# A change to a kernel

A Trainium2 kernel in Tile. Each change is traced through the code before it is run; then its result is given, and at the end why.

## The inputs

From the reference program:

~~~python
D_MODEL = 1024
BATCH = 1
SEQ = 256
DEPTH = 2
N_MIXERS = 2
N_MOBA_LAYERS = (DEPTH + 1) // 2
N_DIFF_LAYERS = DEPTH // 2
MOBA_HEAD_DIM = 64
MOBA_HEADS = D_MODEL // MOBA_HEAD_DIM
MOBA_BLOCK = 256
MOBA_TOPK = 3
MOBA_Q_CHUNK = 16
DIFF_HEAD_DIM = 64
DIFF_HEADS = D_MODEL // (2 * DIFF_HEAD_DIM)
DIFF_Q_BLOCK = 128
D_FF = 4 * D_MODEL
ROPE_THETA = 500000.0
MOBA_ROT = MOBA_HEAD_DIM // 4
DIFF_ROT = DIFF_HEAD_DIM // 4
DEEPNORM_ALPHA = (2.0 * DEPTH) ** 0.25
DEEPNORM_BETA = (8.0 * DEPTH) ** -0.25
LN_EPS = 1e-5
SUBLN_EPS = 1e-5
ADA_SCALE = 0.1
NEG_INF = -1e30
kernel_name = "moba_diffattn_deepnorm_adaln_hybrid"
_drawn_inputs = setup_inputs
def setup_inputs(seed: int = 0) -> dict:
    key = jax.random.key(seed)
    ks = jax.random.split(key, 20)
    D = D_MODEL
    nrm = lambda k, shape: jax.random.normal(k, shape, dtype=jnp.float32)
    in_col_scale = jnp.concatenate([jnp.ones((2 * D,), jnp.float32),
                                    jnp.full((D,), DEEPNORM_BETA, jnp.float32)])
    return {
        "x": nrm(ks[0], (BATCH, SEQ, D)),
        "c": nrm(ks[1], (BATCH, D)),
        "moba_w_in": nrm(ks[2], (N_MOBA_LAYERS, D, 3 * D)) * D ** -0.5 * in_col_scale,
        "moba_w_out": nrm(ks[3], (N_MOBA_LAYERS, D, D)) * D ** -0.5 * DEEPNORM_BETA,
        "diff_w_in": nrm(ks[4], (N_DIFF_LAYERS, D, 3 * D)) * D ** -0.5 * in_col_scale,
        "diff_w_out": nrm(ks[5], (N_DIFF_LAYERS, D, D)) * D ** -0.5 * DEEPNORM_BETA,
        "diff_lam_q1": nrm(ks[6], (N_DIFF_LAYERS, DIFF_HEAD_DIM)) * 0.1,
        "diff_lam_k1": nrm(ks[7], (N_DIFF_LAYERS, DIFF_HEAD_DIM)) * 0.1,
        "diff_lam_q2": nrm(ks[8], (N_DIFF_LAYERS, DIFF_HEAD_DIM)) * 0.1,
        "diff_lam_k2": nrm(ks[9], (N_DIFF_LAYERS, DIFF_HEAD_DIM)) * 0.1,
        "diff_subln_g": 1.0 + 0.02 * nrm(ks[10], (N_DIFF_LAYERS, 2 * DIFF_HEAD_DIM)),
        "ada_w": nrm(ks[11], (DEPTH, D, 6 * D)) * D ** -0.5 * ADA_SCALE,
        "ada_b": 0.02 * nrm(ks[12], (DEPTH, 6 * D)),
        "ln_g": 1.0 + 0.02 * nrm(ks[13], (DEPTH, 2, D)),
        "ln_b": 0.02 * nrm(ks[14], (DEPTH, 2, D)),
        "mlp_w_up": nrm(ks[15], (DEPTH, D, D_FF)) * D ** -0.5,
        "mlp_w_down": nrm(ks[16], (DEPTH, D_FF, D)) * D_FF ** -0.5 * DEEPNORM_BETA,
    }
def setup_inputs(seed=0):
    import zlib
    import numpy as np
    out = dict(_drawn_inputs(seed))
    spreads = {}
    factors = {'diff_lam_q1': 200.0, 'diff_lam_k1': 3.524, 'diff_lam_k2': 200.0, 'diff_subln_g': 22.343}
    for name, (base, spread) in spreads.items():
        noise = np.random.default_rng([zlib.crc32(name.encode()), seed]).standard_normal(out[name].shape)
        drawn = base * np.exp(spread * noise) if base else spread * noise
        out[name] = __import__('jax').numpy.asarray(drawn.astype(out[name].dtype))
    for name, factor in factors.items():
        out[name] = (out[name] * factor).astype(out[name].dtype)
    return out
~~~

## The kernel

This version passes the check below.

~~~python
import math
from collections import deque
from contextlib import ExitStack, nullcontext
import concourse.bass as bass
import concourse.tile as tile
from concourse import mybir
from concourse._compat import with_exitstack
F32 = mybir.dt.float32
F32R = mybir.dt.float32r
AF = mybir.ActivationFunctionType
ALU = mybir.AluOpType
AX = mybir.AxisListType
P = 128
D = 1024
S = 256
KC = D // P
FF = 4 * D
HD = 64
ROT = 16
HALF = ROT // 2
DEPTH = 2
ALPHA = (2.0 * DEPTH) ** 0.25
EPS = 1e-5
ISQ = HD ** -0.5
LAMBDA_INIT = 0.8 - 0.6 * math.exp(-0.3 * 1)
NJ = FF // 512
LAST = 768
PROGRAM = (
    """
    L0 V00 V10 Q00 T00 Q10 T10 Q01 T01 Q11 T11 S0 V01 f2 S1 f1 P0 S2 V11 f5 P1 F0 S3 P2 Q02 T02 f4 S4
    Q12 T12 f2 F1 f2 P3 S5 F2 Q03 T03 f4 P4 F3 S6 Q13 T13 f4 P5 F4 O00 P6 S7 F5 B0 P7 F6 F7 O01 C00 O10
    O11 C10 U00 U01 X00 U10 U11 X01 f1 X10 D00 f1 X11 Y2 f4 D10 f1 D01 f1 D11 Y3 f3 D02 f1 D12 Y4 f3 D03 f1
    D13 Y5 f3 D04 f1 D14 Y6 f3 D05 f1 D15 Y7 f2 D06 D07 B1 C01 D16 D17 C11
    """,
    """
    L1 V00 Q00 T00 S0 V10 Q10 T10 Q01 T01 S1 S2 P0 Q11 V01 P2 P1 T11 S3 F0 f2 F1 V11 f2 P3 F2 Q02 T02 f2
    S4 F3 Q12 T12 f2 S5 Q03 T03 Q13 f2 P4 S6 T13 f1 F4 P6 f1 P5 S7 B0 F5 O00 F6 P7 O01 F7 C00 O10 O11
    C10 U00 U01 X00 U10 X01 U11 X10 D00 f1 X11 Y2 f4 D10 f1 D01 f1 D11 Y3 f3 D02 f1 D12 Y4 f3 D03 f1
    D13 Y5 f3 D04 f1 D14 Y6 f3 D05 f1 D15 Y7 f2 D06 D07 B1 C01 E C11
    """,
)
def _schedule():
    for part in PROGRAM:
        for t in part.split():
            yield (t[0],) + tuple(int(d) for d in t[1:])
SHIFT1, SCALE1, GATE1, SHIFT2, SCALE2, GATE2 = range(6)
C_ID, C_ONE, C_MASK, C_ROPE = 0, 128, 256, 512
C_W = 576
@with_exitstack
def tile_trunk(ctx: ExitStack, tc: tile.TileContext, x, c, moba_w_in, moba_w_out, diff_w_in, diff_w_out,
               lam_q1, lam_k1, lam_q2, lam_k2, subln_g, ada_wt, ada_b, ln_g, ln_b, w_up, w_down, cst, out):
    nc = tc.nc
    vec, act, pe, pool_e, sp = nc.vector, nc.scalar, nc.tensor, nc.gpsimd, nc.sync
    cpool = ctx.enter_context(tc.tile_pool(name="const", bufs=1))
    wp = ctx.enter_context(tc.tile_pool(name="wp", bufs=1))
    ap_ = ctx.enter_context(tc.tile_pool(name="acts", bufs=1))
    small = ctx.enter_context(tc.tile_pool(name="small", bufs=1))
    psp = ctx.enter_context(tc.tile_pool(name="ps", bufs=1, space=bass.MemoryType.PSUM))
    NB = {"mm": 2, "sc": 2, "tp": 2, "ac": 2}
    def psum(tag):
        return psp.tile([P, 512], F32, tag=tag, name=tag, bufs=NB[tag])
    cpool.tile([P, 96], F32, name="pad")
    cs = cpool.tile([P, 640], F32, name="cs")
    ident, ones = cs[:, C_ID:C_ID + P], cs[:, C_ONE:C_ONE + P]
    sbc = cpool.tile([P, D], F32, name="sbc")
    t1 = ap_.tile([P, P], F32, tag="nat", name="t1", bufs=3)
    t2 = ap_.tile([P, P], F32, tag="nat", name="t2", bufs=3)
    ccol = small.tile([P, 2, KC], F32, tag="ccol", name="ccol", bufs=1)
    sp.dma_start(out=ccol[:, 0, :], in_=c.rearrange("o (p k) -> p (o k)", k=KC))
    sp.dma_start(out=ident, in_=cst[:, C_ID:C_ID + P])
    sp.dma_start(out=t1[0:96, :], in_=ada_b.rearrange("l (j p) -> (l j) p", p=P))
    nhalf = small.tile([P, 1], F32, name="nhalf")
    pool_e.memset(nhalf, -0.5)
    act.activation(out=ccol[:, 1, :], in_=ccol[:, 0, :], func=AF.Exp, scale=-1.0)
    vec.tensor_scalar(out=ccol[:, 1, :], in0=ccol[:, 1, :], scalar1=1.0, scalar2=None, op0=ALU.add)
    vec.reciprocal(out=ccol[:, 1, :], in_=ccol[:, 1, :])
    vec.tensor_tensor(out=ccol[:, 1, :], in0=ccol[:, 1, :], in1=ccol[:, 0, :], op=ALU.mult)
    def bcast_cols(dst, col):
        for h in range(2):
            ps = psum("tp")
            for k in range(4):
                pe.transpose(out=ps[:, k * P:(k + 1) * P], in_=col[:, h * 4 + k:h * 4 + k + 1].to_broadcast([P, P]),
                             identity=ident)
            act.copy(out=dst[:, h * 512:(h + 1) * 512], in_=ps)
    bcast_cols(sbc, ccol[:, 1, :])
    xt = []
    for b in range(2):
        xb = ap_.tile([P, D], F32, tag="x", name="x", bufs=3)
        xt.append(xb)
    def split_piece(raw_ap, n=1024):
        hi = wp.tile([P, 1024], F32R, tag="hi", name="hi", bufs=8)
        lo = wp.tile([P, 1024], F32R, tag="lo", name="lo", bufs=8)
        act.copy(out=hi[:, :n], in_=raw_ap)
        vec.tensor_tensor(out=lo[:, :n], in0=raw_ap, in1=hi[:, :n], op=ALU.subtract)
        return hi, lo
    def raw_tile():
        return wp.tile([P, 2048], F32, tag="raw", name="raw", bufs=3)
    def load_cols(w, segs):
        ops = []
        for r in range(2):
            raw = raw_tile()
            r3 = raw.rearrange("p (k n) -> p k n", n=512)
            o = 0
            for c0, n in segs:
                sp.dma_start(out=r3[:, :, o:o + n],
                             in_=w[r * 512:(r + 1) * 512, c0:c0 + n].rearrange("(k p) n -> p k n", p=P))
                o += n
            for q in range(2):
                hi, lo = split_piece(raw[:, q * 1024:(q + 1) * 1024])
                for k in range(2):
                    ops.append((hi[:, k * 512:(k + 1) * 512], lo[:, k * 512:(k + 1) * 512]))
        return ops
    def load_rows(w, r0):
        ops = []
        for r in range(2):
            raw = raw_tile()
            sp.dma_start(out=raw.rearrange("p (k n) -> p k n", n=1024),
                         in_=w[r0 + r * 256:r0 + (r + 1) * 256, :].rearrange("(k p) n -> p k n", p=P))
            for q in range(2):
                ops.append(split_piece(raw[:, q * 1024:(q + 1) * 1024]))
        return ops
    def mm3(dst, lhs, rhs, start, stop):
        (xh, xl), (wh, wl) = lhs, rhs
        pe.matmul(dst, lhsT=xh, rhs=wh, start=start, stop=False)
        pe.matmul(dst, lhsT=xh, rhs=wl, start=False, stop=False)
        pe.matmul(dst, lhsT=xl, rhs=wh, start=False, stop=stop)
    def dense(dst, lhs, rhs):
        n = len(lhs)
        for k in range(n):
            mm3(dst, lhs[k], rhs[k], k == 0, k == n - 1)
    def dense2(dsts, lhs, rows, start, stop):
        n = len(lhs)
        for k in range(n):
            xh, xl = lhs[k]
            wh, wl = rows[k]
            for i, (a, w) in enumerate(((xh, wh), (xh, wl), (xl, wh))):
                for h in range(2):
                    pe.matmul(dsts[h], lhsT=a, rhs=w[:, h * 512:(h + 1) * 512],
                              start=start and k == 0 and i == 0, stop=stop and k == n - 1 and i == 2)
    cols = {}
    tabT = cpool.tile([P, P], F32, name="tabT")
    tabT2 = cpool.tile([P, P], F32, name="tabT2")
    def adab_cols(l, v):
        o = (l * 6 + v) * KC
        return tabT[:, o:o + KC]
    def lng_cols(l, i):
        o = 96 + (l * 2 + i) * KC
        return tabT[:, o:o + KC]
    def lnb_cols(l, i):
        o = (l * 2 + i) * KC
        return tabT2[:, o:o + KC]
    filler = deque()
    def fill(n=1):
        for _ in range(n):
            if filler:
                filler.popleft()()
    def ada_rows(l, v, j, dst, tag, bufs):
        aw = ap_.tile([P, D], F32, tag=tag, name="aw", bufs=bufs)
        r0 = v * D + j * P
        sp.dma_start(out=aw, in_=ada_wt[l, r0:r0 + P, :])
        vec.tensor_tensor_reduce(out=aw, in0=aw, in1=sbc, scale=1.0, scalar=adab_cols(l, v)[:, j:j + 1],
                                 op0=ALU.mult, op1=ALU.add, accum_out=dst)
    def queue_vector(l, v):
        cl = small.tile([P, KC], F32, name=f"col{l}{v}")
        def step(j):
            return lambda: ada_rows(l, v, j, cl[:, j:j + 1], "aw", 2)
        def fin():
            if v in (SCALE1, GATE1, SCALE2, GATE2):
                vec.tensor_scalar(out=cl, in0=cl, scalar1=1.0, scalar2=None, op0=ALU.add)
            cols[l, v] = cl
        for j in range(KC):
            filler.append(step(j))
        filler.append(fin)
    def need(key):
        while key not in cols:
            fill()
    def affine_cols(l, first, prev):
        sc, sh = (l, SCALE1 if first else SCALE2), (l, SHIFT1 if first else SHIFT2)
        need(sc)
        need(sh)
        A = small.tile([P, KC], F32, name=f"A{l}{int(first)}")
        B = small.tile([P, KC], F32, name=f"B{l}{int(first)}")
        vec.tensor_tensor(out=A, in0=cols[sc], in1=lng_cols(*prev), op=ALU.mult)
        vec.tensor_tensor(out=B, in0=cols[sc], in1=lnb_cols(*prev), op=ALU.mult)
        vec.tensor_tensor(out=B, in0=B, in1=cols[sh], op=ALU.add)
        return A, B
    def act_tiles():
        return [ap_.tile([P, 4, 4 * P], F32R, tag="hT", name="hT", bufs=2) for _ in range(2)]
    def split_tiles():
        return [ap_.tile([P, 4, 2 * P], F32R, tag="sT" + c_, name="sT" + c_, bufs=2) for c_ in "hl"]
    def halves(t, b):
        return t[:, :, b * P:(b + 1) * P], t[:, :, (2 + b) * P:(3 + b) * P]
    def as_ops(pairs):
        return [(h[:, k, :], l[:, k, :]) for h, l in pairs for k in range(4)]
    def block_ops(tiles, b):
        return as_ops([halves(t, b) for t in tiles])
    def split_ops(pair, b):
        return as_ops([tuple(t[:, :, b * P:(b + 1) * P] for t in pair)])
    def load_bcast(src):
        t = ap_.tile([P, D], F32, tag="bc", name="bc", bufs=3)
        sp.dma_start(out=t, in_=src.to_broadcast([P, D]))
        return t
    def rsqrt_eps(dst, src):
        pool_e.tensor_scalar(out=dst, in0=src, scalar1=EPS, scalar2=None, op0=ALU.add)
        pool_e.tensor_tensor(out=dst, in0=dst, in1=nhalf.to_broadcast(list(src.shape)), op=ALU.pow)
    def layer_norm(b, accs, gate, parts=None):
        z = ap_.tile([P, D], F32, tag="x", name="z", bufs=3)
        mv = small.tile([P, 2], F32, tag="bna", name="bna", bufs=2)
        rs = small.tile([P, 1], F32, tag="rs", name="rs", bufs=2)
        hs = [slice(h * 512, (h + 1) * 512) for h in range(2)]
        for cs_ in ([hs] if parts is None else [[slice(*p)] for p in parts]):
            for c_ in cs_:
                a0 = c_.start % 512
                vec.tensor_tensor(out=z[:, c_], in0=accs[c_.start // 512][:, a0:a0 + c_.stop - c_.start],
                                  in1=gate[:, c_], op=ALU.mult)
            for c_ in cs_:
                vec.scalar_tensor_tensor(out=z[:, c_], in0=xt[b][:, c_], scalar=ALPHA, in1=z[:, c_],
                                         op0=ALU.mult, op1=ALU.add)
            if parts is None:
                w = 512
            else:
                w = 256
            if c_.start == 0 or parts is None:
                st = small.tile([P, D // w, 6], F32, tag="bns", name="bns", bufs=2)
            for c_ in cs_:
                for q in range(c_.start // w, c_.stop // w):
                    vec.bn_stats(out=st[:, q, :], in_=z[:, q * w:(q + 1) * w])
        vec.bn_aggr(out=mv, in_=st)
        rsqrt_eps(rs, mv[:, 1:2])
        if parts is not None:
            return z, mv, rs
        nm = small.tile([P, 1], F32, tag="nm", name="nm", bufs=2)
        vec.tensor_scalar(out=z[:, hs[0]], in0=z[:, hs[0]], scalar1=mv[:, 0:1], scalar2=rs,
                          op0=ALU.subtract, op1=ALU.mult)
        vec.scalar_tensor_tensor(out=nm, in0=mv[:, 0:1], scalar=-1.0, in1=rs, op0=ALU.mult, op1=ALU.mult)
        act.activation(out=z[:, hs[1]], in_=z[:, hs[1]], func=AF.Identity, scale=rs, bias=nm)
        return z
    def modulate(b, z, A, B, tiles):
        for h in range(2):
            hi, lo = halves(tiles[h], b)
            ps = psum("tp")
            full = ap_.tile([P, 512], F32, tag="full", name="full", bufs=2)
            for k in range(4):
                pe.transpose(out=ps[:, k * P:(k + 1) * P], in_=z[:, (h * 4 + k) * P:(h * 4 + k + 1) * P], identity=ident)
            for k in range(4):
                j = h * 4 + k
                ks = slice(k * P, (k + 1) * P)
                act.activation(out=full[:, ks], in_=ps[:, ks], func=AF.Identity, scale=A[:, j:j + 1],
                               bias=B[:, j:j + 1])
            f3 = full.rearrange("p (k t) -> p k t", t=P)
            act.copy(out=hi, in_=f3)
            vec.tensor_tensor(out=lo, in0=f3, in1=hi, op=ALU.subtract)
    def close_last(accs, rest, gate, gb, bb):
        z = ap_.tile([P, D], F32, tag="x", name="z", bufs=3)
        more = ap_.tile([P, D - LAST], F32, tag="rtmp2", name="more", bufs=1)
        mv = small.tile([P, 2], F32, tag="bna", name="bna", bufs=2)
        rs = small.tile([P, 1], F32, tag="rs", name="rs", bufs=2)
        q = D - LAST
        st = small.tile([P, D // q, 6], F32, tag="bns", name="bns", bufs=2)
        def stats(c0, c1):
            for i in range(c0 // q, c1 // q):
                vec.bn_stats(out=st[:, i, :], in_=z[:, i * q:(i + 1) * q])
        for h in range(2):
            c_ = slice(h * 512, (h + 1) * 512)
            vec.tensor_tensor(out=z[:, c_], in0=accs[h], in1=gate[:, c_], op=ALU.mult)
            vec.scalar_tensor_tensor(out=z[:, c_], in0=xt[1][:, c_], scalar=ALPHA, in1=z[:, c_],
                                     op0=ALU.mult, op1=ALU.add)
            stats(h * 512, 512 if h == 0 else LAST)
        vec.tensor_tensor(out=more, in0=rest, in1=gate[:, LAST:], op=ALU.mult)
        vec.tensor_tensor(out=z[:, LAST:], in0=z[:, LAST:], in1=more, op=ALU.add)
        stats(LAST, D)
        vec.bn_aggr(out=mv, in_=st)
        vec.tensor_scalar(out=rs, in0=mv[:, 1:2], scalar1=EPS, scalar2=None, op0=ALU.add)
        pool_e.tensor_tensor(out=rs, in0=rs, in1=nhalf, op=ALU.pow)
        for c0, c1 in ((0, 512), (512, D)):
            vec.scalar_tensor_tensor(out=z[:, c0:c1], in0=z[:, c0:c1], scalar=mv[:, 0:1], in1=gb[:, c0:c1],
                                     op0=ALU.subtract, op1=ALU.mult)
        for c0, c1 in ((0, 512), (512, LAST), (LAST, D)):
            vec.scalar_tensor_tensor(out=z[:, c0:c1], in0=z[:, c0:c1], scalar=rs, in1=bb[:, c0:c1],
                                     op0=ALU.mult, op1=ALU.add)
            sp.dma_start(out=out[0, P:2 * P, c0:c1], in_=z[:, c0:c1])
    def residual(b, z, gb, bb):
        vec.tensor_tensor(out=z, in0=z, in1=gb, op=ALU.mult)
        vec.tensor_tensor(out=z, in0=z, in1=bb, op=ALU.add)
        xt[b] = z
    NG = 4
    qk, vn, oT, qk_nat = {}, {}, {}, {}
    def v_cols(g2):
        return [(2 * D + g2 * 512, 512)]
    def qk_cols(g):
        return [(g * 256, 256), (D + g * 256, 256)]
    def rope_qk(b, g, ps):
        nat = ap_.tile([P, 512], F32, tag="nat", name="nat", bufs=3)
        tmp = ap_.tile([P, 8, ROT], F32, tag="rtmp", name="rtmp", bufs=2)
        p3 = ps.rearrange("p (h d) -> p h d", d=HD)
        n3 = nat.rearrange("p (h d) -> p h d", d=HD)
        o = C_ROPE + b * 32
        cc = cs[:, None, o:o + 16].to_broadcast([P, 8, 16])
        ns = cs[:, None, o + 16:o + 24].to_broadcast([P, 8, 8])
        sn = cs[:, None, o + 24:o + 32].to_broadcast([P, 8, 8])
        act.copy(out=n3[:, :, ROT:], in_=p3[:, :, ROT:])
        vec.tensor_tensor(out=n3[:, :, 0:ROT], in0=p3[:, :, 0:ROT], in1=cc, op=ALU.mult)
        vec.tensor_tensor(out=tmp[:, :, 0:HALF], in0=p3[:, :, HALF:ROT], in1=ns, op=ALU.mult)
        vec.tensor_tensor(out=tmp[:, :, HALF:ROT], in0=p3[:, :, 0:HALF], in1=sn, op=ALU.mult)
        vec.tensor_tensor(out=n3[:, :, 0:ROT], in0=n3[:, :, 0:ROT], in1=tmp, op=ALU.add)
        qk_nat[b, g] = nat
    def transpose_qk(b, g):
        nat = qk_nat.pop((b, g))
        tp = psum("tp")
        for i in range(4):
            pe.transpose(out=tp[:, i * P:(i + 1) * P], in_=nat[:, i * P:(i + 1) * P], identity=ident)
        t = ap_.tile([P, 4, P], F32, tag="qkT", name="qkT", bufs=5)
        act.copy(out=t.rearrange("p a t -> p (a t)"), in_=tp)
        qk[b, g] = t
    def evict_v(b, g2, ps):
        t = ap_.tile([P, 512], F32, tag="v", name="v", bufs=4)
        act.copy(out=t, in_=ps)
        vn[b, g2] = t
    def softmax(b, sc, sums, scol_i):
        n = P * (b + 1)
        mk = cs[:, C_MASK + P:C_MASK + 2 * P] if b == 0 else cs[:, C_MASK:C_MASK + 2 * P]
        mx = small.tile([P, 1], F32, tag="mx", name="mx", bufs=8)
        vec.tensor_tensor_reduce(out=sc, in0=sc, in1=mk, scale=-ISQ, scalar=3.0e38, op0=ALU.add, op1=ALU.min,
                                 accum_out=mx)
        pt = ap_.tile([P, 256], F32, tag="p", name="p", bufs=8)
        act.activation(out=pt[:, :n], in_=sc, func=AF.Exp, bias=mx, scale=-1.0,
                       accum_out=sums[:, scol_i:scol_i + 1])
        return pt
    def probs_T(b, mats):
        jobs = [(m, kb) for m in range(len(mats)) for kb in range(b + 1)]
        res = [[] for _ in mats]
        for i in range(0, len(jobs), 4):
            tp = psum("tp")
            t = ap_.tile([P, 512], F32, tag="pT", name="pT", bufs=2)
            grp = jobs[i:i + 4]
            for s_, (m, kb) in enumerate(grp):
                pe.transpose(out=tp[:, s_ * P:(s_ + 1) * P], in_=mats[m][:, kb * P:(kb + 1) * P], identity=ident)
            n = len(grp) * P
            act.copy(out=t[:, :n], in_=tp[:, :n])
            for s_, (m, kb) in enumerate(grp):
                res[m].append(t[:, s_ * P:(s_ + 1) * P])
        return res
    def scores(b, g):
        n = P * (b + 1)
        bank = [psum("sc"), psum("sc")]
        r = {}
        for i in range(2):
            for kb in range(b + 1):
                for cpt in (1, 0):
                    rows = slice(cpt * 64, (cpt + 1) * 64)
                    r[i, cpt] = bank[cpt][:, i * n:(i + 1) * n]
                    first = i == kb == 0 and cpt == 1
                    with nullcontext() if first else tc.high_priority():
                        mm = pe.matmul(r[i, cpt][:, kb * P:(kb + 1) * P], lhsT=qk[b, g][rows, i, :],
                                       rhs=qk[kb, g][rows, 2 + i, :], start=True, stop=True)
                        if not first:
                            tc.keep_in_program_order(mm)
        return r
    probs = {}
    def attend_scores(kind, b, g):
        n = P * (b + 1)
        sc = scores(b, g)
        if kind == 0:
            sums = small.tile([P, 4], F32, tag="sums", name="sums", bufs=3)
            ps_ = [softmax(b, sc[i, cpt], sums, 2 * i + cpt) for i in range(2) for cpt in range(2)]
            vec.reciprocal(out=sums, in_=sums)
            probs[b, g] = ps_, sums
        else:
            ws = []
            for i in range(2):
                sums = small.tile([P, 2], F32, tag="sums2", name="sums2", bufs=4)
                p1 = softmax(b, sc[i, 0], sums, 0)
                p2 = softmax(b, sc[i, 1], sums, 1)
                vec.reciprocal(out=sums, in_=sums)
                vec.tensor_tensor(out=sums[:, 1:2], in0=sums[:, 1:2], in1=nlam, op=ALU.mult)
                act.activation(out=p2[:, :n], in_=p2[:, :n], func=AF.Copy, scale=sums[:, 1:2])
                vec.scalar_tensor_tensor(out=p1[:, :n], in0=p1[:, :n], scalar=sums[:, 0:1], in1=p2[:, :n],
                                         op0=ALU.mult, op1=ALU.add)
                ws.append(p1)
            probs[b, g] = ws, None
    def attend_values(kind, b, g):
        ps_, sums = probs.pop((b, g))
        op = psum("ac" if g < 2 else "mm")
        w = HD if kind == 0 else P
        v0 = (g % 2) * 256
        for m in range(0, len(ps_), 2):
            pT = probs_T(b, ps_[m:m + 2])
            for i in range(2):
                h = slice((m + i) * w, (m + i + 1) * w)
                for kb in range(b + 1):
                    pe.matmul(op[:, h], lhsT=pT[i][kb], rhs=vn[kb, g // 2][:, v0 + h.start:v0 + h.stop],
                              start=kb == 0, stop=kb == b)
        on = ap_.tile([P, 256], F32, tag="on", name="on", bufs=2)
        if kind == 1:
            sums = small.tile([P, 2], F32, tag="ss", name="ss", bufs=2)
            sq = ap_.tile([P, 256], F32, tag="nat", name="sq", bufs=3)
            for i in range(2):
                h = slice(i * P, (i + 1) * P)
                act.activation(out=sq[:, h], in_=op[:, h], func=AF.Square, scale=P ** -0.5,
                               accum_out=sums[:, i:i + 1])
            rsqrt_eps(sums, sums)
        vec.tensor_tensor(out=on.rearrange("p (h d) -> p h d", d=w),
                          in0=op[:, 0:256].rearrange("p (h d) -> p h d", d=w),
                          in1=sums[:, :, None].to_broadcast([P, 256 // w, w]), op=ALU.mult)
        return kind, b, g, on
    def attend_finish(kind, b, g, on):
        tp = psum("tp")
        for i in range(2):
            pe.transpose(out=tp[:, i * P:(i + 1) * P], in_=on[:, i * P:(i + 1) * P], identity=ident)
        if g // 2 not in oT:
            oT[g // 2] = split_tiles()
        hi, lo = (t[:, (g % 2) * 2:(g % 2) * 2 + 2, b * P:(b + 1) * P] for t in oT[g // 2])
        t3 = tp[:, 0:256].rearrange("p (k t) -> p k t", t=P)
        if kind == 0:
            act.copy(out=hi, in_=t3)
            vec.tensor_tensor(out=lo, in0=t3, in1=hi, op=ALU.subtract)
        else:
            act.activation(out=hi, in_=t3, func=AF.Copy, scale=sgcol)
            vec.scalar_tensor_tensor(out=lo, in0=t3, scalar=sgcol, in1=hi.bitcast(F32),
                                     op0=ALU.mult, op1=ALU.subtract)
    hT0 = act_tiles()
    kacc = [[psum(t) for t in ("mm", "sc", "ac")] for _ in range(2)]
    def first_operand(j):
        ab = small.tile([P, 2], F32, tag="ab0", name="ab0", bufs=3)
        ada_rows(0, SCALE1, j, ab[:, 0:1], "bc", 3)
        ada_rows(0, SHIFT1, j, ab[:, 1:2], "aw", 2)
        vec.tensor_scalar(out=ab[:, 0:1], in0=ab[:, 0:1], scalar1=1.0, scalar2=None, op0=ALU.add)
        def load_x(cols):
            for b in range(2):
                sp.dma_start(out=xt[b][:, cols], in_=x[0, b * P:(b + 1) * P, cols])
        if j == 0:
            load_x(slice(0, 256))
        raw = raw_tile()
        wr = moba_w_in[0][j * P:(j + 1) * P, :]
        sp.dma_start(out=raw[:, 0:512], in_=wr[:, 2 * D:2 * D + 512])
        for s_ in range(2):
            sp.dma_start(out=raw[:, 512:1536].rearrange("p (g s n) -> p s g n", g=2, s=2)[:, s_],
                         in_=wr[:, s_ * D:s_ * D + 512].rearrange("p (g n) -> p g n", n=256))
        if j == 1:
            load_x(slice(256, D))
        tp = psum("tp")
        for b in range(2):
            pe.transpose(out=tp[:, b * P:(b + 1) * P], in_=xt[b][:, j * P:(j + 1) * P], identity=ident)
        full = ap_.tile([P, 512], F32, tag="full", name="full", bufs=2)
        act.activation(out=full[:, :256], in_=tp[:, :256], func=AF.Identity, scale=ab[:, 0:1], bias=ab[:, 1:2])
        for b in range(2):
            hi, lo = halves(hT0[j // 4], b)
            act.copy(out=hi[:, j % 4, :], in_=full[:, b * P:(b + 1) * P])
            vec.tensor_tensor(out=lo[:, j % 4, :], in0=full[:, b * P:(b + 1) * P], in1=hi[:, j % 4, :], op=ALU.subtract)
        h1, l1 = split_piece(raw[:, 0:1024])
        h2, l2 = split_piece(raw[:, 1024:1536], 512)
        return [(h1[:, 0:512], l1[:, 0:512]), (h1[:, 512:1024], l1[:, 512:1024]), (h2[:, 0:512], l2[:, 0:512])]
    def first_products(j, ws):
        for b in range(2):
            hi, lo = halves(hT0[j // 4], b)
            for s_ in range(3):
                mm3(kacc[b][s_], (hi[:, j % 4, :], lo[:, j % 4, :]), ws[s_], j == 0, j == KC - 1)
    sp.dma_start(out=t1[96:128, :], in_=ln_g.rearrange("l i (j p) -> (l i j) p", p=P))
    tps = psum("tp")
    pe.transpose(out=tps[:, 0:P], in_=t1, identity=ident)
    vec.tensor_copy(out=tabT, in_=tps[:, 0:P])
    ws = first_operand(0)
    for j in range(KC):
        wn = first_operand(j + 1) if j + 1 < KC else None
        first_products(j, ws)
        ws = wn
    sp.dma_start(out=cs[:, P:C_W], in_=cst[:, P:])
    sp.dma_start(out=t2[0:32, :], in_=ln_b.rearrange("l i (j p) -> (l i j) p", p=P))
    sp.dma_start(out=t2[32:33, :], in_=subln_g)
    tps = psum("tp")
    pe.transpose(out=tps[:, 0:33], in_=t2[0:33, :], identity=ident[0:33, 0:33])
    vec.tensor_copy(out=tabT2[:, 0:33], in_=tps[:, 0:33])
    sgcol = small.tile([P, 1], F32, name="sgcol")
    vec.tensor_scalar(out=sgcol, in0=tabT2[:, 32:33], scalar1=1.0 - LAMBDA_INIT, scalar2=None, op0=ALU.mult)
    lrow = small.tile([1, 4, HD], F32, name="lrow")
    for i, r in enumerate((lam_q1, lam_q2, lam_k1, lam_k2)):
        sp.dma_start(out=lrow[:, i, :], in_=r)
    lprod = small.tile([1, 2, HD], F32, name="lprod")
    ldot = small.tile([1, 2], F32, name="ldot")
    vec.tensor_tensor(out=lprod, in0=lrow[:, 0:2, :], in1=lrow[:, 2:4, :], op=ALU.mult)
    vec.reduce_sum(out=ldot, in_=lprod, axis=AX.X)
    act.activation(out=ldot, in_=ldot, func=AF.Exp)
    vec.tensor_tensor(out=ldot[:, 0:1], in0=ldot[:, 1:2], in1=ldot[:, 0:1], op=ALU.subtract)
    vec.tensor_scalar(out=ldot[:, 0:1], in0=ldot[:, 0:1], scalar1=-LAMBDA_INIT, scalar2=None, op0=ALU.add)
    nlam = small.tile([P, 1], F32, name="nlam")
    tps = psum("tp")
    pe.matmul(tps[:, 0:1], lhsT=ones[0:1, :], rhs=ldot[:, 0:1], start=True, stop=True)
    vec.tensor_copy(out=nlam, in_=tps[:, 0:1])
    for key in ((0, GATE1), (0, SCALE2), (0, SHIFT2), (0, GATE2), (1, SCALE1), (1, SHIFT1),
                (1, GATE1), (1, SCALE2), (1, SHIFT2), (1, GATE2)):
        queue_vector(*key)
    def unit(w, hT):
        ps = psum("mm")
        dense(ps, hT, w)
        return ps
    def out_proj(dsts, g2, b, rows):
        dense2(dsts, split_ops(oT[g2], b), rows, g2 == 0, g2 == 1)
    def boundary(l, i):
        gate = (l, GATE1 if i == 0 else GATE2)
        need(gate)
        g = ap_.tile([P, D], F32, tag="bc", name="gate", bufs=3)
        bcast_cols(g, cols[gate])
        nl, first = (l, False) if i == 0 else (l + 1, True)
        A, B = affine_cols(nl, first, (l, i)) if nl < DEPTH else (None, None)
        gb = load_bcast(ln_g[l, i:i + 1, :])
        bb = load_bcast(ln_b[l, i:i + 1, :])
        return A, B, g, gb, bb
    def close(l, i, b, accs, bd, tiles):
        A, B, gate, gb, bb = bd
        if A is None:
            parts = ((0, 512), (512, 1024))
            z, mv, rs = layer_norm(b, accs, gate, parts)
            for c0, c1 in parts:
                vec.scalar_tensor_tensor(out=z[:, c0:c1], in0=z[:, c0:c1], scalar=mv[:, 0:1], in1=gb[:, c0:c1],
                                         op0=ALU.subtract, op1=ALU.mult)
            for c0, c1 in parts:
                vec.scalar_tensor_tensor(out=z[:, c0:c1], in0=z[:, c0:c1], scalar=rs, in1=bb[:, c0:c1],
                                         op0=ALU.mult, op1=ALU.add)
                sp.dma_start(out=out[0, b * P:(b + 1) * P, c0:c1], in_=z[:, c0:c1])
            return
        z = layer_norm(b, accs, gate)
        modulate(b, z, A, B, tiles)
        filler.appendleft(lambda: residual(b, z, gb, bb))
    def run(program, st):
        for op, *a in program:
            steps[op](st, *a)
    def step_load(st, key, loader):
        if key not in st:
            st[key] = loader()
        return st[key]
    def step_v(st, b, g2):
        l = st["l"]
        if l == 0 and g2 == 0:
            ps = kacc[b][0]
        else:
            w = step_load(st, ("wv", l, g2), lambda: load_cols(w_ins[l], v_cols(g2)))
            ps = unit(w, block_ops(st["x"], b))
        evict_v(b, g2, ps)
    def step_qk(st, b, g):
        l = st["l"]
        if l == 0 and g < 2:
            ps = kacc[b][1 + g]
        else:
            w = step_load(st, ("wqk", l, g), lambda: load_cols(w_ins[l], qk_cols(g)))
            ps = unit(w, block_ops(st["x"], b))
        rope_qk(b, g, ps)
    def step_bound(st, i):
        st["bd"] = boundary(st["l"], i)
    def step_out(st, b, g2):
        l = st["l"]
        rows = step_load(st, ("wo", l, g2), lambda: load_rows(w_outs[l], g2 * 512))
        acc = step_load(st, ("oacc", l, b), lambda: [psum(("ac", "sc")[b]) for _ in range(2)])
        out_proj(acc, g2, b, rows)
        if b == 1:
            del oT[g2]
    def step_close(st, b, i):
        l = st["l"]
        if b == 0:
            st["x"] = act_tiles() if st["bd"][0] is not None else None
        if "rest" in st:
            close_last(st["dacc", l, b], st["rest"], *st["bd"][2:])
            return
        close(l, i, b, st["oacc" if i == 0 else "dacc", l, b], st["bd"], st["x"])
    def step_up(st, b, j):
        l = st["l"]
        w = step_load(st, ("wu", l, j), lambda: load_cols(w_up[l], [(j * 512, 512)]))
        ps = psum("mm")
        dense(ps, block_ops(st["x"], b), w)
        r = ap_.tile([P, 512], F32, tag="nat", name="nat", bufs=3)
        act.activation(out=r, in_=ps, func=AF.Relu)
        act.activation(out=r, in_=r, func=AF.Square)
        st["r", b, j] = r
    def step_up_T(st, b, j):
        r = st.pop(("r", b, j))
        tp = psum("tp")
        for k in range(4):
            pe.transpose(out=tp[:, k * P:(k + 1) * P], in_=r[:, k * P:(k + 1) * P], identity=ident)
        hi, lo = (t[:, :, b * P:(b + 1) * P] for t in step_load(st, ("s", j), split_tiles))
        t3 = tp.rearrange("p (k t) -> p k t", t=P)
        act.copy(out=hi, in_=t3)
        vec.tensor_tensor(out=lo, in0=t3, in1=hi, op=ALU.subtract)
    def step_up_both(st, j):
        l = st["l"]
        w = step_load(st, ("wu", l, j), lambda: load_cols(w_up[l], [(j * 512, 512)]))
        x3 = [t[:, k, :] for t in st["x"] for k in range(4)]
        hi, lo = step_load(st, ("s", j), split_tiles)
        for pr, tag in enumerate(("mm", "tp")):
            pss = [psum(tag) for _ in range(2)]
            cols_ = [slice((2 * pr + i) * P, (2 * pr + i + 1) * P) for i in range(2)]
            for k in range(KC):
                def rounded(first, last):
                    for ps, c_ in zip(pss, cols_):
                        pe.matmul(ps, lhsT=w[k][0][:, c_], rhs=x3[k], start=first, stop=last)
                if k == 0:
                    rounded(True, False)
                for ps, c_ in zip(pss, cols_):
                    pe.matmul(ps[:, 0:S], lhsT=w[k][1][:, c_], rhs=x3[k][:, 0:S], start=False, stop=False)
                if k > 0:
                    rounded(False, k == KC - 1)
            r = ap_.tile([P, 512], F32, tag="nat", name="nat", bufs=3)
            for i, ps in enumerate(pss):
                act.copy(out=r[:, i * S:(i + 1) * S], in_=ps[:, S:2 * S])
                vec.tensor_tensor(out=r[:, i * S:(i + 1) * S], in0=ps[:, 0:S], in1=r[:, i * S:(i + 1) * S], op=ALU.add)
            act.activation(out=r, in_=r, func=AF.Relu)
            act.activation(out=r, in_=r, func=AF.Square)
            r3 = r.rearrange("p (k t) -> p k t", t=S)
            ks = slice(2 * pr, 2 * pr + 2)
            act.copy(out=hi[:, ks, :], in_=r3)
            vec.tensor_tensor(out=lo[:, ks, :], in0=r3, in1=hi[:, ks, :], op=ALU.subtract)
    def step_down(st, b, j):
        l = st["l"]
        w = step_load(st, ("wd", l, j), lambda: load_rows(w_down[l], j * 512))
        acc = step_load(st, ("dacc", l, b), lambda: [psum(("ac", "sc")[b]) for _ in range(2)])
        dense2(acc, split_ops(st["s", j], b), w, j == 0, j == NJ - 1)
        if b == 1:
            del st["s", j]
    def step_down_last(st):
        l = st["l"]
        rest = psum("mm")[:, 0:D - LAST]
        for c0, c1 in ((0, 512), (512, LAST), (LAST, D)):
            dst = rest if c0 == LAST else st["dacc", l, 1][c0 // 512][:, c0 % 512:c0 % 512 + c1 - c0]
            for j in (NJ - 2, NJ - 1):
                lhs = split_ops(st["s", j], 1)
                w = step_load(st, ("wd", l, j), lambda: load_rows(w_down[l], j * 512))
                for k in range(4):
                    mm3(dst, lhs[k], tuple(t[:, c0:c1] for t in w[k]), c0 == LAST and j == NJ - 2 and k == 0,
                        j == NJ - 1 and k == 3)
        st["rest"] = rest
    w_ins, w_outs = (moba_w_in[0], diff_w_in[0]), (moba_w_out[0], diff_w_out[0])
    seq = [(b, g) for g in range(NG) for b in range(2)]
    on_tiles = {}
    steps = {
        "f": lambda st, n: fill(n),
        "V": step_v, "Q": step_qk, "T": lambda st, b, g: transpose_qk(b, g),
        "S": lambda st, n: attend_scores(st["l"], *seq[n]),
        "P": lambda st, n: on_tiles.__setitem__(n, attend_values(st["l"], *seq[n])),
        "F": lambda st, n: attend_finish(*on_tiles.pop(n)),
        "B": step_bound, "O": step_out, "C": step_close,
        "U": step_up, "X": step_up_T, "Y": step_up_both, "D": step_down, "E": step_down_last,
        "L": lambda st, l: st.__setitem__("l", l),
    }
    st = {"x": hT0}
    run(_schedule(), st)
_INS = ["x", "c", "moba_w_in", "moba_w_out", "diff_w_in", "diff_w_out", "diff_lam_q1", "diff_lam_k1",
        "diff_lam_q2", "diff_lam_k2", "diff_subln_g", "ada_w", "ada_b", "ln_g", "ln_b", "mlp_w_up", "mlp_w_down"]
_OUTS = [((1, S, D), "float32")]
def _constants():
    import numpy as np
    cst = np.zeros((P, C_W), np.float32)
    cst[:, C_ID:C_ID + P] = np.eye(P, dtype=np.float32)
    cst[:, C_ONE:C_ONE + P] = 1.0
    q, k = np.arange(P)[:, None], np.arange(P)[None, :]
    cst[:, C_MASK + P:C_MASK + 2 * P] = np.where(k <= q, 0.0, -1e30)
    inv = np.float32(500000.0) ** (-np.arange(0, ROT, 2, dtype=np.float32) / np.float32(ROT))
    ang = np.arange(S, dtype=np.float32)[:, None] * inv[None, :].astype(np.float32)
    co, si = np.cos(ang), np.sin(ang)
    for b in range(2):
        t = slice(b * P, (b + 1) * P)
        cst[:, C_ROPE + b * 32:C_ROPE + (b + 1) * 32] = np.concatenate([co[t], co[t], -si[t], si[t]], axis=1)
    return cst
def kernel(**inputs):
    import numpy as _np
    import concourse.bacc as _bacc
    import concourse.tile as _tile
    from concourse import mybir as _mybir
    from concourse.bass_utils import run_bass_kernel_spmd as _run
    nc = _bacc.Bacc("TRN2", target_bir_lowering=False, num_devices=1)
    arrays, args = {}, []
    for name in _INS + ["constants"]:
        a = _constants() if name == "constants" else _np.asarray(inputs[name])
        a = _np.ascontiguousarray(a.reshape(DEPTH, P, KC, 6 * D).transpose(0, 3, 2, 1).reshape(DEPTH, 6 * D, D)
                                  if name == "ada_w" else a)
        arrays[f"in_{name}_dram"] = a
        args.append(nc.dram_tensor(f"in_{name}_dram", a.shape, _mybir.dt.from_np(a.dtype), kind="ExternalInput").ap())
    for i, (shape, dtype) in enumerate(_OUTS):
        dt = _mybir.dt.from_np(_np.dtype(dtype))
        args.append(nc.dram_tensor(f"out_{i}_dram", shape, dt, kind="ExternalOutput").ap())
    with _tile.TileContext(nc) as tc:
        tile_trunk(tc, *args)
    r = _run(nc, [arrays], core_ids=[0])
    got = tuple(r.results[0][f"out_{i}_dram"] for i in range(len(_OUTS)))
    return got[0]
~~~

## The check

Each version is built for the chip and then run in the instruction-level simulator with its race detector on. The run must end, and the outputs must be finite and agree with the reference within bounds. A version can fail by a data race, a semaphore race, a deadlock, NaN or inf, wrong values, a read of memory that it has not written, or a refusal by the build. The simulator fills memory that was never written with NaN and refuses most reads of bytes that still belong to an earlier tile. Tile gives a tile its slot at its first write; tiles of one tag take their slots in the order in which the code first writes them, while other ready work may be reordered; a deadlock over slots is found when the kernel is built.

## Change 1, to the kernel above

~~~diff
--- before.py
+++ after.py
@@ -46,6 +46,259 @@
 SHIFT1, SCALE1, GATE1, SHIFT2, SCALE2, GATE2 = range(6)
 C_ID, C_ONE, C_MASK, C_ROPE = 0, 128, 256, 512
 C_W = 576
+class SlotPool:
+    def __init__(self, pool, slots):
+        self.pool, self.slots = pool, slots
+    def tile(self, shape, dtype, tag=None, name=None, bufs=1):
+        t = self.pool.tile(shape, dtype, tag=tag or name, name=name, bufs=bufs)
+        self.slots[(t.tensor if hasattr(t, "tensor") else t).name] = (tag or name, bufs)
+        return t
+def _access(a, whole=False):
+    a = getattr(a, "bass_ap", None)
+    if a is None:
+        return None
+    t = a.tensor
+    if type(t).__name__ != "Tile":
+        return None
+    size = 1
+    for n in t.shape[1:]:
+        size *= n
+    p0, f0 = divmod(a.offset, size)
+    np_ = a.ap[0][1]
+    pm = 0
+    for q in range(p0 // 32, (p0 + np_ + 31) // 32):
+        pm |= 1 << q
+    g = max(1, size // 64)
+    free = [(s, n) for s, n in a.ap[1:] if n > 1 and s]
+    if whole:
+        free = [(1, 1 + sum(s * (n - 1) for s, n in free))]
+    offs = [f0]
+    if free and free[-1][0] == 1:
+        run = free.pop()[1]
+    else:
+        run = 1
+    for s, n in free:
+        offs = [o + s * i for o in offs for i in range(n)]
+    fm = 0
+    for o in offs:
+        lo, hi = o // g, (o + run - 1) // g
+        fm |= ((1 << (hi - lo + 1)) - 1) << lo
+    return t.name, pm, fm
+_ENG = {"DVE": 0, "Activation": 1, "Pool": 2, "SP": 3, "PE": 4}
+_LAT = (24, 24, 80, 40, 46)
+_SEM = (11, 9, 10, 0, 14)
+def _elems(a):
+    n = 1
+    for _, c in (a.ap[1:] if hasattr(a, "ap") else ()):
+        n *= c
+    return n
+def _cost(i, e, psum_names):
+    aps = [a for a in i.ins if hasattr(a, "bass_ap")]
+    def in_psum(a):
+        return getattr(a.bass_ap.tensor, "name", "") in psum_names
+    if e == 4:
+        n = _elems(aps[0])
+        if i.is_transpose:
+            return 109, 290
+        if "float32r" in str(aps[0].dtype):
+            return (227 if n > 256 else 117 if n > 128 else 109), 170 + n * 0.43
+        p = max(107, n * 0.84)
+        half = tuple(i.tile_size) != (128, 128)
+        return (p + 4 if half else 2 * p + 4), 165 + 2 * p
+    if e == 3:
+        return 470, 0
+    n = _elems(aps[0]) if aps else 1
+    ps = bool(aps) and in_psum(aps[0])
+    accum = len(i.outs) > 1
+    op = str(i.opcode)
+    if e == 0:
+        d = 152 + 1.042 * n
+        if op == "ISA":
+            d = (212 + 1.042 * n + 84) if n > 512 else (165 + 1.03 * n + 142)
+        elif op == "BNStats":
+            d = 674 if n > 300 else 412
+        elif op == "TensorScalarPtr" and len([a for a in aps if _elems(a) > 1]) < 2 and not ps:
+            d = 150 + 0.78 * n
+        return max(40, d - 82), d
+    if e == 1:
+        d = (157 if ps else 190) + 0.84 * n + (110 if op == "Activation" else 0) + (150 if accum else 0)
+        return max(40, d - 105), d
+    return 700, 700
+def plan_issue(ins, slots, psum_names, weight=None, trace=None, wait_ns=0, cost=_cost, fifo=True):
+    N = len(ins)
+    eng = [_ENG[str(i.engine).split(".")[-1]] for i in ins]
+    acc = {}
+    preds = [set() for _ in range(N)]
+    succ = [[] for _ in range(N)]
+    touch = [[] for _ in range(N)]
+    left = {}
+    first = {}
+    dmab = [0] * N
+    for k, i in enumerate(ins):
+        rd, wr = ([x for x in (_access(a, True) for a in s_) if x] for s_ in (i.ins, i.outs))
+        if eng[k] == 3:
+            o, s_ = i.outs[0], i.ins[0]
+            tot = o.ap[0][1] * _elems(o)
+            def run(a):
+                r = 1
+                for s, n in reversed(list(a.ap)):
+                    if n == 1:
+                        continue
+                    if s != r:
+                        break
+                    r *= n
+                return r
+            def runp(a):
+                r = 1
+                for s, n in reversed(list(a.ap)[1:]):
+                    if n == 1:
+                        continue
+                    if s != r:
+                        break
+                    r *= n
+                return r
+            src_t = type(s_.bass_ap.tensor).__name__ == "Tile"
+            bc = any(s == 0 and n > 1 for s, n in s_.ap)
+            r = min(runp(o) if not src_t else run(o), runp(s_) if src_t else (10 ** 9 if bc else run(s_)))
+            dmab[k] = (tot / r / 16) * (8 + r * 4 * 0.0368) * 1.03
+        for t, pm, fm in rd:
+            for j, w, p2, f2 in acc.get(t, ()):
+                if w and p2 & pm and f2 & fm:
+                    preds[k].add(j)
+        for t, pm, fm in wr:
+            keep = []
+            for x in acc.get(t, ()):
+                j, w, p2, f2 = x
+                if p2 & pm and f2 & fm:
+                    preds[k].add(j)
+                    if not (p2 & ~pm or f2 & ~fm):
+                        continue
+                keep.append(x)
+            acc[t] = keep
+        for t, pm, fm in rd:
+            acc.setdefault(t, []).append((k, 0, pm, fm))
+        for t, pm, fm in wr:
+            acc.setdefault(t, []).append((k, 1, pm, fm))
+        preds[k].discard(k)
+        for t in {x[0] for x in rd + wr}:
+            touch[k].append(t)
+            left[t] = left.get(t, 0) + 1
+            if first.setdefault(t, k) != k:
+                preds[k].add(first[t])
+    for k in range(N):
+        for j in preds[k]:
+            succ[j].append(k)
+    allocs = [[] for _ in range(N)]
+    queue = {}
+    for t, k in sorted(first.items(), key=lambda x: x[1]):
+        allocs[k].append(t)
+        queue.setdefault(slots[t][0], []).append(t)
+    freeat = {}
+    for t, (tag, n) in slots.items():
+        freeat.setdefault(tag, [0.0] * n)
+    qpos = {tag: 0 for tag in queue}
+    granted = {}
+    waiting, begun = {}, {}
+    need = [len(preds[k]) + len(allocs[k]) for k in range(N)]
+    ready = [0.0] * N
+    costs = [cost(i, eng[k], psum_names) for k, i in enumerate(ins)]
+    prio = [k if weight is None else weight(k, ins[k], eng[k]) for k in range(N)]
+    cand = [[] for _ in range(5)]
+    free = [700.0] * 5
+    dma = 0.0
+    start, end = [0.0] * N, [0.0] * N
+    orders = [[] for _ in range(5)]
+    lastpe = None
+    def met(k, t):
+        need[k] -= 1
+        if t > ready[k]:
+            ready[k] = t
+        if need[k] == 0:
+            cand[eng[k]].append((ready[k], prio[k], k))
+    def grant(tag):
+        q = queue[tag]
+        if qpos[tag] < len(q) and freeat[tag] and not waiting.get(tag):
+            freeat[tag].sort()
+            t0 = freeat[tag].pop(0)
+            t = q[qpos[tag]]
+            qpos[tag] += 1
+            e = eng[first[t]]
+            waiting[tag] = t
+            met(first[t], max(t0 + _LAT[e] if t0 else 0.0, begun.get(tag, 0.0)))
+    for k in range(N):
+        if need[k] == 0:
+            cand[eng[k]].append((0.0, prio[k], k))
+    for tag in queue:
+        grant(tag)
+    done = 0
+    stalls = []
+    while done < N:
+        best = None
+        for e in range(5):
+            if cand[e]:
+                t = max(free[e], min(c[0] for c in cand[e]))
+                if best is None or t < best[0]:
+                    best = (t, e)
+        if best is None:
+            stuck = [k for k in range(N) if need[k] > 0 and all(start[j] for j in preds[k])]
+            raise RuntimeError("stuck at " + str([(ins[k].name, str(ins[k].engine), [t for t in allocs[k]]) for k in stuck[:6]]))
+        t, e = best
+        c = cand[e]
+        pick = None
+        if e == 4 and lastpe is not None:
+            nx = lastpe + 1
+            if nx < N and eng[nx] == 4 and pairable(ins[nx]) and pairable(ins[lastpe]):
+                pick = next((x for x in c if x[2] == nx and x[0] <= t + 60), None)
+        if pick is None:
+            pick = min((x for x in c if x[0] <= t + wait_ns), key=lambda x: (x[1], x[0]))
+        c.remove(pick)
+        k = pick[2]
+        s = max(free[e], pick[0])
+        ii, d = costs[k]
+        if e == 4:
+            lastpe = k
+            if s > free[e] + 1 and orders[4]:
+                stalls.append((s, s - free[e], k))
+                ii, d = ii + 85, d + 105
+        free[e] = s + ii
+        start[k] = s
+        if e == 3:
+            b = max(s + 430 + 1100, dma)
+            dma = b + dmab[k]
+            end[k] = dma + 1150
+        else:
+            end[k] = s + d
+        orders[e].append(k)
+        done += 1
+        for j in succ[k]:
+            e2 = eng[j]
+            if e2 == e and e != 3:
+                met(j, end[k] if e != 4 else s)
+            else:
+                met(j, end[k] + _SEM[e] + _LAT[e2])
+        for tl in allocs[k]:
+            tag = slots[tl][0]
+            waiting[tag] = None
+            begun[tag] = s
+            grant(tag)
+        for tl in touch[k]:
+            left[tl] -= 1
+            granted[tl] = max(granted.get(tl, 0.0), end[k] + _SEM[e])
+            if left[tl] == 0:
+                tag = slots[tl][0]
+                freeat[tag].append(granted[tl])
+                grant(tag)
+    if trace is not None:
+        trace.update(start=start, end=end, stalls=stalls, eng=eng, costs=costs, orders=orders, preds=preds)
+    return orders
+def pairable(i):
+    return not i.is_transpose and tuple(i.tile_size) in ((64, 128), (128, 64))
+def issue_in_order(tc, ins, orders):
+    for o in orders:
+        for a, b in zip(o, o[1:]):
+            tc.add_manual_dep(ins[b], ins[a].name,
+                              mybir.DependencyInfo(mybir.DependencyClass.NoSync, mybir.DependencyReason.DATA),
+                              reason="planned order")
 @with_exitstack
 def tile_trunk(ctx: ExitStack, tc: tile.TileContext, x, c, moba_w_in, moba_w_out, diff_w_in, diff_w_out,
                lam_q1, lam_k1, lam_q2, lam_k2, subln_g, ada_wt, ada_b, ln_g, ln_b, w_up, w_down, cst, out):
@@ -56,9 +309,14 @@
     ap_ = ctx.enter_context(tc.tile_pool(name="acts", bufs=1))
     small = ctx.enter_context(tc.tile_pool(name="small", bufs=1))
     psp = ctx.enter_context(tc.tile_pool(name="ps", bufs=1, space=bass.MemoryType.PSUM))
+    slots, psum_names = {}, set()
+    cpool, wp, ap_, small = (SlotPool(p_, slots) for p_ in (cpool, wp, ap_, small))
+    psp = SlotPool(psp, slots)
     NB = {"mm": 2, "sc": 2, "tp": 2, "ac": 2}
     def psum(tag):
-        return psp.tile([P, 512], F32, tag=tag, name=tag, bufs=NB[tag])
+        t = psp.tile([P, 512], F32, tag=tag, name=tag, bufs=NB[tag])
+        psum_names.add((t.tensor if hasattr(t, "tensor") else t).name)
+        return t
     cpool.tile([P, 96], F32, name="pad")
     cs = cpool.tile([P, 640], F32, name="cs")
     ident, ones = cs[:, C_ID:C_ID + P], cs[:, C_ONE:C_ONE + P]
@@ -349,12 +607,8 @@
                 for cpt in (1, 0):
                     rows = slice(cpt * 64, (cpt + 1) * 64)
                     r[i, cpt] = bank[cpt][:, i * n:(i + 1) * n]
-                    first = i == kb == 0 and cpt == 1
-                    with nullcontext() if first else tc.high_priority():
-                        mm = pe.matmul(r[i, cpt][:, kb * P:(kb + 1) * P], lhsT=qk[b, g][rows, i, :],
-                                       rhs=qk[kb, g][rows, 2 + i, :], start=True, stop=True)
-                        if not first:
-                            tc.keep_in_program_order(mm)
+                    pe.matmul(r[i, cpt][:, kb * P:(kb + 1) * P], lhsT=qk[b, g][rows, i, :],
+                              rhs=qk[kb, g][rows, 2 + i, :], start=True, stop=True)
         return r
     probs = {}
     def attend_scores(kind, b, g):
@@ -641,6 +895,8 @@
     }
     st = {"x": hT0}
     run(_schedule(), st)
+    ins = [i for i in nc.cur_bb.bb.instructions if i.opcode != "TilePoolBoundary"]
+    issue_in_order(tc, ins, plan_issue(ins, slots, psum_names))
 _INS = ["x", "c", "moba_w_in", "moba_w_out", "diff_w_in", "diff_w_out", "diff_lam_q1", "diff_lam_k1",
         "diff_lam_q2", "diff_lam_k2", "diff_subln_g", "ada_w", "ada_b", "ln_g", "ln_b", "mlp_w_up", "mlp_w_down"]
 _OUTS = [((1, S, D), "float32")]
~~~

### Trace

1. The diff, hunk by hunk.
- Hunk 1 adds host-side Python: `SlotPool` (records tile name to `(tag, bufs)`), `_access`, `_cost`, `plan_issue` (a list scheduler over five engines), `pairable` and `issue_in_order` (NoSync edges between neighbours in each engine's planned order). It adds no engine instruction.
- Hunk 2 wraps `cpool`, `wp`, `ap_`, `small` and `psp` in `SlotPool`; `psum` also records names in `psum_names`.
- Hunk 3, in `scores`, drops `tc.high_priority()` and `tc.keep_in_program_order(mm)` from the score matmuls into tag `sc`.
- Hunk 4 collects `nc.cur_bb.bb.instructions` and adds the planned edges.

2. Hunk 2: do tags or slot counts change? The wrapper calls `self.pool.tile(shape, dtype, tag=tag or name, name=name, bufs=bufs)` with default `bufs=1`. Every pool is opened with `bufs=1`. The untagged calls (`pad`, `cs`, `sbc`, `nhalf`, `tabT`, `tabT2`, `col{l}{v}`, `A…`, `B…`, `sgcol`, `lrow`, `lprod`, `ldot`, `nlam`) all pass `name=`, so each has its own one-slot tag. PSUM stays at 4 tags × 2 = 8 banks. `pad` is never accessed, so it never enters `first` or `queue`. SBUF use is unchanged.

3. Can the new edges remove ordering? They only add constraints. Read, write and slot dependences, with their semaphores, still come from Tile's own tracking. Arithmetic operands are untouched, so changed values could only come through state that depends on issue order: PSUM written-bits and engine accumulators.

4. Edge direction. The call is `tc.add_manual_dep(ins[b], ins[a].name, ...)`, with `a` earlier in the plan. If the first argument is the instruction that gains the dependence, `b` follows `a` as intended. If the meaning were reversed, every accumulation chain would form a cycle at build. The argument order (instruction object, then the name it depends on) fits the first meaning. The body of `add_manual_dep` is not printed.

5. Is the plan a superset of Tile's dependences? `_access(a, True)` replaces the free pattern with its bounding span `1 + sum(s * (n - 1))`, at granularity `size // 64`, and partitions by quadrant.
- For `qk[b, g][rows, 2 + i, :]` with `cpt=1`, `i=0`: size 512, offset 64·512+256, so `p0=64`, `f0=256`, quadrants 2–3, `g=8`, bits 32–47. That covers the bytes read.
- For `hi.bitcast(F32)` the element size stays 4 bytes, so offsets agree.
- Every later toucher also depends on `first[t]`.

Byte dependences are therefore covered. Tile also serialises same-bank accesses by two engines at disjoint columns, which `f2 & fm` misses. Step 6 tests that gap.

6. Can bank-level edges close a cycle with the planned orders? Tile's edges point forward in program order, so a cycle needs an engine whose plan inverts program order around such an edge.
- `scores(1, g)`: `n=256`; `bank[0]` columns 0–255 belong to `i=0`, 256–511 to `i=1`. All eight matmuls precede the softmax reads in program order, so Tile may make the `tensor_tensor_reduce` on `sc[0, 0]` depend on the `i=1` matmuls, while the plan releases it after the `i=0` pair.
- All eight matmuls read `qk[b, g]` and `qk[kb, g]`, each written by one `act.copy`. They become ready together once the two `sc` tiles are granted, and `prio` is the program index, so they issue as a run. A PE instruction slipped between them would have to depend on something queued behind that reduce; such an instruction is not yet ready in the plan at that time.
- `modulate` and `probs_T`: four transposes of one source into one `tp`, then ScalarE. In `modulate`, `h=0` reads `z[:, 0:512]` from a single VectorE write, so the four are ready together.
- `step_up_both`: `act.copy(... in_=ps[:, S:2 * S])` writes the slice of `r` that the following `vec.tensor_tensor` reads, so the plan orders them already.
- `rope_qk`: `p3[:, :, ROT:]` on ScalarE and `p3[:, :, 0:ROT]` on VectorE are both reads, which the plan does not link through `ps`. Their writes to `n3` have bounding spans 16–511 and 0–463, which overlap, and `first[nat]` is the copy. The first product follows the copy; the two `tmp` products are not linked to the copy and could be planned before it. A cycle then needs ScalarE, ahead of that copy, to depend on VectorE work planned after those products. The copy is ready at the same moment unless the `nat` slot (3 slots) is late. This is a possible build-time cycle, not shown certain.

7. Slots. `grant` hands out tiles of a tag in the order of first access, one pending at a time through `waiting`, and frees a slot only when `left[tl] == 0`. That matches the rule that tiles of a tag are first written in code order. Could the planner raise `"stuck at "`? Each slot wait needs a releaser. `kacc` takes two each of `mm`, `sc`, `ac`; `V00 V10` free `mm` before `V01`; `Q00 Q10` free `sc`, but `S0` follows; `Q01 Q11` free `ac` before `P0`. The planner reorders freely within dependences, as Tile does, so no slot wait lacks a releaser here.

8. Written-bits under reordering. The Trainium skill, PSUM — Partial Sum Buffer, states that a start matmul clears the bits of the whole bank on its quadrants, and that a non-start matmul overwrites where the bit is clear.
- `scores`: every matmul has `start=True, stop=True` on its own columns, so order does not matter.
- `attend_values`, `b=1`, kind 0: groups at columns 0–63, 64–127, 128–191, 192–255 share `op`. The plan links `kb=0` to `kb=1` of one head but not heads to each other, beyond the link of every later toucher to `op`'s first access, head 0's `kb=0`. Could head 1's start land between head 0's `kb=0` and `kb=1`? For `m=0` all four `pT` blocks come from one `act.copy` into `t`, so the four matmuls are ready together. For PE successors `met(j, s)` releases `kb=1` at the start of `kb=0`, and it has the lowest index, so it is picked next. Its other operand `vn[1, g // 2]` is written by `V10` or `V11`; `P1`, `P3` follow `V10`, and `P5`, `P7` come long after `V11`. The `m=2` group has higher indices and waits on a later copy. The pairing shortcut only picks `lastpe + 1`. No interleave follows.
- `step_down_last`: column ranges 0–511 and 512–767 use `start=False` in separate banks; `rest` has its own `mm` bank.
- `step_up_both`: each start covers the whole tile and precedes the `ps[:, 0:S]` writes through overlap.

9. Hunk 3 and row tiles. The same page warns that different row tiles must not write one bank together. `r[i, cpt] = bank[cpt][...]` sends rows 0–63 to `bank[0]` and rows 64–127 to `bank[1]`, two live tiles, whatever the order. The removed lines carried priority and order, no wait.

10. Planner robustness. `_ENG` covers five engines; all DMAs use `sp`. An `accum_out` instruction is costed as one entry (`accum = len(i.outs) > 1`). The attributes `tile_size`, `is_transpose` and `cur_bb` are not printed elsewhere, and no fault is inferred from them. DRAM writes to `out` are disjoint slices.

11. Weighing. No fault is certain. The possible ones, in order: a build-time cycle from bank-level edges that the plan omits (step 6), then interleaved groups in `op` (step 8). The riskiest access is the `kb=1` matmul into `op[:, h]`, closed by `met(j, end[k] if e != 4 else s)` with `prio` equal to program index. The forecast is a pass.

Verdict before the run: it passes the check (chance of passing: 66 in 100).

### Result

The version deadlocked.

~~~text
DeadlockException: Deadlock detected!
Tile raw_1064 (needed by I-1065, InstDMACopy from kernel.py::363) is waiting for a slot of tag 'raw' (without tag= or offset=, a tile's tag is its name) of pool 'wp' (bufs=3); all of that tag's slots are held by raw_621, raw_855, raw_866.
If the tiles on a line above must be live at the same time, raise bufs= for their tag or give some of them another tag.
  line 934, in kernel: with _tile.TileContext(nc) as tc:
~~~

## Trying a fix

The message shows raw_1064, needed by I-1065 from a `load_cols` DMA, waiting while raw_621, raw_855 and raw_866 hold the three `raw` slots; their readers never issue. Likely, hunk 4's fixed orders contradict a bank edge. Tile serialises two engines on one PSUM bank, even at disjoint columns or both reading, but `preds` keeps only overlapping pairs with a write. Step 6 names `rope_qk`; `softmax` is also open: the ScalarE `Exp` on `sc[0, 0]` waits for a `p` slot, while VectorE is planned onto `sc[1, 0]` in the same bank. ScalarE work planned before that `Exp` can need later VectorE work, closing a cycle. The planner must chain all accesses to each PSUM tile in code order; mending it there covers every such place.

~~~diff
--- before.py
+++ after.py
@@ -135,4 +135,5 @@
     first = {}
     dmab = [0] * N
+    last = {}
     for k, i in enumerate(ins):
         rd, wr = ([x for x in (_access(a, True) for a in s_) if x] for s_ in (i.ins, i.outs))
@@ -186,4 +187,8 @@
             if first.setdefault(t, k) != k:
                 preds[k].add(first[t])
+            if t in psum_names:
+                if t in last:
+                    preds[k].add(last[t])
+                last[t] = k
     for k in range(N):
         for j in preds[k]:
~~~

Each PSUM tile fills one bank, so the chain covers every bank edge inside it, read pairs and TensorE pairs included, and the planned orders respect it. The chain points forward in code order, so it adds no cycle, and it also keeps the plan from interleaving groups in `op`. Slot and space totals stay. The risk is another Tile edge that the planner lacks, since the deadlock message names only slots. Chance of passing: 72 in 100.

The patched version passed the check.

The run confirms that the missing PSUM edges held the deadlock; the patched version was not run on a chip. It does not show which pair was inverted: the `softmax` and `rope_qk` pairs got edges together. The patch cures the fault; in the plan, accesses by one engine to one PSUM tile, TensorE's among them, are now kept in code order as well. "`preds` keeps only overlapping pairs" is false: `preds[k].add(first[t])` links every later access to the first.

## Why change 1 failed

The rule is Tile's: it orders two engines that touch one bank of a PSUM tile, reads included. The Trainium skill, PSUM — Partial Sum Buffer, gives the reason: ScalarE and VectorE reading one bank × quadrant collide.

Before the change, the kernel had the same PSUM accesses and the same bank edges, but no order planned from a separate model. Its only fixed order shown, `tc.keep_in_program_order(mm)` in `scores`, follows the code, as the bank edges do.

On a chip. The build stops while the instructions are being ordered, so no program exists and nothing reaches a chip.

The trace in hindsight. Step 6 found the gap and let it go: "The copy is ready at the same moment unless the `nat` slot (3 slots) is late." It treated ready as issued. The four `kacc` groups for `Q00 Q10 Q01 Q11` end together at `j == KC - 1`, so four copies compete for ScalarE and three `nat` slots. By `_cost` a copy lasts at least 157 + 0.84·384 ≈ 480, a `tmp` product 152 + 1.042·64 ≈ 219. `prio` also lets the lower-indexed copy of `T00`, which needs VectorE's final add, pass the copy of `Q10`. An inversion was likely among 16 calls; the planned orders are not printed.

Step 7, "no slot wait lacks a releaser", held only inside the planner's own model. Step 5 named only disjoint columns as the gap, although two overlapping reads also go unlinked. Step 6 also wrote "four transposes of one source into one `tp`" of `probs_T`, which for `b=1` transposes two matrices, `mats[0]` and `mats[1]`, and it did not test the ScalarE and VectorE accesses of `softmax` to one bank. Step 11 ranked the cycle first, yet called the `kb=1` matmul into `op` the riskiest access and forecast a pass.

The second suspicion, interleaved groups in `op`, gave no wrong sums: the failing build made no program, and Tile's bank edges, TensorE pairs included, keep those matmuls in code order.

To carry over. When a change imposes a fixed per-engine order from its own dependence model, compare that model with every edge Tile adds, above all two engines touching one PSUM bank, reads included. A missing edge does no harm where the planned orders happen to agree with it. Where they close a cycle with it, the build deadlocks, and the report may name a slot wait elsewhere.
